# Modulated block with pooling, gated linear attention and a mixture of experts

A Trainium2 kernel in raw Bass, and a series of changes to it. Each change is traced through the code, then its result is given.

The kernel runs one program per engine, ordered by counting semaphores. In a first phase the sync queue streams weight units through four `ring` slots, the tensor engine works through a list of jobs over eight PSUM banks, and the scalar and vector engines read those banks out, counted by `job_done`, `out_scalar` and `out_vector`. The expert phase handles 16 pairs of experts, 4 per trip, with eight `ring` slots whose loads are counted by `landed`. In each pair tokens are gathered by one-hot matmuls, sent through the up and down products and combined into `acc` by the vector engine, with further rounds when an expert has more than 64 tokens. A tail scales `acc`, adds the saved `x1`, adds the last pair's result, normalises and stores.

## The inputs

The reference program's inputs, by name, type and shape:

~~~text
x: float32 [1, 512, 1024]
c: float32 [1, 1024]
w_mod: float32 [1, 1024, 6144]
b_mod: float32 [1, 6144]
w_in: float32 [1, 1024, 2080]
w_pool: float32 [1, 4, 128, 128]
pool_scale: float32 [1, 512]
w_gk_up: float32 [1, 2, 16, 256]
b_gk: float32 [1, 2, 256]
gla_norm_g: float32 [1, 128]
w_out: float32 [1, 1024, 1024]
w_router: float32 [1024, 32]
b_router: float32 [32]
w1: float32 [1, 32, 1024, 512]
w3: float32 [1, 32, 1024, 512]
w2: float32 [1, 32, 512, 1024]
final_g: float32 [1024]
~~~

## The kernel

This version passes the check below. Parts that the changes do not touch are left out, as marked.

~~~python
from contextlib import ExitStack
import numpy as np
import concourse.bass as bass
from concourse import mybir
F32 = mybir.dt.float32
F32R = mybir.dt.float32r
BF16 = mybir.dt.bfloat16
I32 = mybir.dt.int32
ALU = mybir.AluOpType
ACT = mybir.ActivationFunctionType
AX_X = mybir.AxisListType.X
P = 128
D = 1024
S = 512
KD = D // P
NT = S // P
DG = 512
WINDOWS = (2, 4, 8, 16)
HEADS, DK, DV = 4, 64, 128
RANK = 16
CHUNK = 64
NCH = S // CHUNK
GATE_NORM = 16.0
E_N, G_N, EPG = 32, 4, 8
DFF = 512
KF = DFF // P
EPS = 1e-6
CAP = 64
PAIRS = E_N // 2
ROUNDS = S // CAP
UNIT = 4096
SLOTS = 8
PRE_SLOTS = 4
UPP = 6
PPI = 4
ITERS = PAIRS // PPI
EXTRA_STEPS = 14
EXTRA_UP = 6
EXTRA_AHEAD = EXTRA_STEPS - EXTRA_UP + 1
A_AHEAD = Y_AHEAD = 2
SC = dict(c=(0, 8), bmod=(8, 24), pscale=(24, 28), bgk=(28, 32), ng=(32, 33), eps=(33, 34))
SC_N = 34
CP = dict(ident=(0, 128), iota=(128, 192), off=(192, 200))
CP_N = 200
CT = dict(reset=(0, 512), ones=(512, 640), sel=(640, 768), lower=(768, 896), fold=(896, 928))
CT_N = 928
CM_N = 256
CE_N = 2 * 26
# ... lines 49 to 55 left out
POOL_AT, POOL_N, EDGE_N = pool_offsets()
# ... lines 57 to 81 left out
JOBS = ([f"mr{i}" for i in range(4)] + ["mcol"] + [f"xT{k}" for k in range(KD)]
# ... lines 83 to 93 left out
JOB = {n: i for i, n in enumerate(JOBS)}
assert len(JOB) == len(JOBS)
STREAM = (["m0", "m1", "m2", "m3", "u", "qk", "v", "g"] + [f"m{i}" for i in range(4, 12)] + ["wo0", "wo1"])
SU = {n: i for i, n in enumerate(STREAM)}
PRE_UNITS = len(STREAM)
SPLIT = ["u", "qk", "v", "g", "wo0", "wo1"]
DEPTH = 4
LAST_JOB = ["u3", "k1", "v3", "g3", "wo03", "wo13"]
OUT_SCALAR = ([f"mr{i}" for i in range(4)] + [f"xT{k}" for k in range(KD)]
# ... lines 103 to 108 left out
OUT_VECTOR = (["mcol"] + [f"v{i}" for i in range(4)] + [f"mb{i}" for i in range(4, 8)]
# ... lines 110 to 114 left out
PRE_USES = [len(range(i, PRE_UNITS, PRE_SLOTS)) if i < PRE_SLOTS else 0 for i in range(SLOTS)]
def build(nc, A, out, g2_row, x1_row):
    ctx = ExitStack()
    with ctx:
        def sb(name, shape, dt=F32):
            return ctx.enter_context(nc.sbuf_tensor(name, shape, dt))
        def sem(name):
            return ctx.enter_context(nc.semaphore(name))
# ... lines 123 to 132 left out
        YA = SLOTS * UNIT + 4 * UNIT
# ... lines 134 to 164 left out
        def take(n):
            at[0] += n
            assert at[0] <= 960
            return keep[:, at[0] - n:at[0]]
# ... lines 169 to 242 left out
        bank = [ctx.enter_context(nc.psum_tensor(f"bank{i}", [P, 512], F32)) for i in range(8)]
        def sems(names):
            return [sem(n) for n in names.split()]
        landed = [sem(f"landed{i}") for i in range(SLOTS)]
        x_in = [sem(f"x_in{t}") for t in range(NT)]
        cols_in, ident_in, keep_in, tmp_in, small_in, wr_in, bias_in = sems(
            "cols_in ident_in keep_in tmp_in small_in wr_in bias_in")
        job_done, out_scalar, out_vector = sems("job_done out_scalar out_vector")
        vector_chain, pool_chain = sems("vector_chain pool_chain")
        cs_ready, cb_ready, ssq_ready, std_ready, xn_ready = sems("cs_ready cb_ready ssq_ready std_ready xn_ready")
        h_parts, wr_parts, w_hi_ready, w_lo_ready, chunk_used = sems("h_parts wr_parts w_hi_ready w_lo_ready chunk_used")
        cat_hi_ready, cat_lo_ready, h2_hi_ready, h2_lo_ready, x1_saved = sems(
            "cat_hi_ready cat_lo_ready h2_hi_ready h2_lo_ready x1_saved")
        pads_zero, pooled, neg_abs, gate_exp, softplus, b_ready = sems("pads_zero pooled neg_abs gate_exp softplus b_ready")
        exp_ready, qe_ready, kd_ready, att_zero = sems("exp_ready qe_ready kd_ready att_zero")
        ss_done, ss_root, rst_ready, cat_ready, scaled, h2_ready, lgt_done, lgt_out, chosen, routed = sems(
            "ss_done ss_root rst_ready cat_ready scaled h2_ready lgt_done lgt_out chosen routed")
        g2_saved, moe_init = sems("g2_saved moe_init")
        rank_cols, p_ready, gath, rows_ready, turned, xg_ready, pt_psum, pt_ready, w_ready = sems(
            "rank_cols onehot_ready gathered rows_ready turned xg_ready pt_psum pt_ready w_ready")
        a_done, sil_ready, hid_ready, t_done, hidt_ready = sems(
            "up_done sil_ready hid_ready hid_transposed hidt_ready")
        y_done, yh_ready, yl_ready, c_done, acc_done = sems("down_done yh_ready yl_ready combined acc_done")
        extra, extra_vector, extra_c = sems("extra_step extra_vector extra_combined")
        fin_add, end_pool = sems("fin_add end_pool")
        end_ready, tail_in, fin_mul, fin_ssq, fin_std, fin_rec, fin, stored = sems(
            "end_ready tail_in fin_mul fin_ssq fin_std fin_rec fin stored")
        block = ctx.enter_context(nc.Block())
        w_mod, w_in, w_out = A["w_mod"][0], A["w_in"][0], A["w_out"][0]
        def rows(w):
            return w.rearrange("(k p) n -> p k n", p=P)
        def unit(slot, k):
            return ring[:, slot, :].rearrange("p (k n) -> p k n", k=k)
# ... lines 276 to 283 left out
            i = dict(u=0, qk=1, v=2, g=3)[name]
            return rows(w_in)[:, :, i * 512:(i + 1) * 512]
        s0 = (UPP * (PAIRS - 1) - 2) % SLOTS
        assert s0 + 1 < SLOTS
        tail_x = ring[:, s0, :].rearrange("p (t n) -> p t n", t=NT)
        tail_g2, tail_fg = ring[:, s0 + 1, 0:D], ring[:, s0 + 1, D:2 * D]
        w1_r = A["w1"][0].rearrange("e (k p) n -> p e k n", p=P)
        w3_r = A["w3"][0].rearrange("e (k p) n -> p e k n", p=P)
        w2_r = A["w2"][0].rearrange("e (k p) n -> p e k n", p=P)
        def landed_at(n, it):
            slot = n % SLOTS
            return 16 * (PRE_USES[slot] + n // SLOTS + 1) + 16 * 3 * it
        def further_rounds(eng, p, extra_round):
            most = eng.value_load(count_i[0:1, bass.ds(p, 1)], min_val=0, max_val=S)
            with eng.If(most > CAP):
                extra_round(1)
                with eng.If(most > 2 * CAP):
                    with eng.Fori(2, ROUNDS) as r:
                        with eng.If(most > r * CAP):
                            extra_round(r)
        def used_up(eng, n):
            name = STREAM[n]
            if name in SPLIT:
                count = KD * (SPLIT.index(name) + 1)
                eng.wait_ge(w_hi_ready, count)
                eng.wait_ge(w_lo_ready, count)
            else:
                eng.wait_ge(job_done, JOB["mr" + name[1:]] + 1)
        @block.sync
        def _(sp):
            x_r = A["x"][0].rearrange("(t p) n -> p t n", p=P)
            sp.dma_start(cols, A["cols"]).then_inc(cols_in, 16)
            for t in range(NT):
                sp.dma_start(x1[:, t, :], x_r[:, t, :]).then_inc(x_in[t], 16)
            for n in range(PRE_UNITS):
                slot = n % PRE_SLOTS
                if n >= PRE_SLOTS:
                    used_up(sp, n - PRE_SLOTS)
                sp.dma_start(unit(slot, KD), pre_source(n)).then_inc(landed[slot], 16)
            def expert_unit(n, it):
                slot = n % SLOTS
                pair, k = n // UPP, n % UPP
                e = 2 * (PPI * it + pair) + k % 2
                w, kk = ((w1_r, KD), (w3_r, KD), (w2_r, KF))[k // 2]
                src = w[:, bass.ds(e, 1), :, :].rearrange("p e k n -> p (e k) n")
                sp.dma_start(unit(slot, kk), src).then_inc(landed[slot], 16)
            for n in range(SLOTS):
                if n < PRE_SLOTS:
                    used_up(sp, [m for m in range(PRE_UNITS) if m % PRE_SLOTS == n][-1])
                elif n == PRE_SLOTS:
                    sp.wait_ge(job_done, JOB["wo13"] + 1)
                    sp.wait_ge(g2_saved, 16)
                elif n == 6:
                    sp.wait_ge(routed, 1)
                    sp.wait_ge(job_done, len(JOBS))
                    sp.wait_ge(out_vector, len(OUT_VECTOR))
                expert_unit(n, 0)
            per = UPP * PPI
            extra_n = sp.alloc_register("sp_extra_rounds")
            sp.reg_mov(extra_n, 0)
            def slot_used_up(n, it):
                pair, k = (n - SLOTS) // UPP, (n - SLOTS) % UPP
                p = PPI * it + pair
                if k == 0:
                    further_rounds(sp, p, lambda r: sp.reg_add(extra_n, extra_n, 1))
                    rounds = sp.snap(extra_n)
                    sp.wait_ge(a_done, 2 * p + (1 + A_AHEAD))
                    sp.wait_ge(extra, rounds * EXTRA_STEPS + 1)
                elif k < 4:
                    sp.wait_ge(a_done, 2 * p + (1 + k // 2 + A_AHEAD))
                else:
                    sp.wait_ge(y_done, 2 * p + (2 + Y_AHEAD))
            with sp.Fori(0, ITERS - 1) as it:
                for n in range(SLOTS, SLOTS + per):
                    slot_used_up(n, it)
                    expert_unit(n, it)
            for n in range(SLOTS, per):
                slot_used_up(n, ITERS - 1)
                expert_unit(n, ITERS - 1)
            sp.wait_ge(x1_saved, 16)
            sp.wait_ge(y_done, 2 * (PAIRS - 1) + Y_AHEAD)
            sp.dma_start(tail_g2, g2_row.to_broadcast([P, D])).then_inc(tail_in, 16)
            sp.dma_start(tail_x, x1_row.rearrange("(t p) n -> p t n", p=P)).then_inc(tail_in, 16)
            sp.dma_start(tail_fg, A["final_g"].rearrange("(a n) -> a n", a=1).to_broadcast([P, D])).then_inc(tail_in, 16)
            out_r = out[0].rearrange("(t p) n -> p t n", p=P)
            for t in range(NT):
                sp.wait_ge(fin, t + 1)
                sp.dma_start(out_r[:, t, :], acc[:, t, :]).then_inc(stored, 16)
            sp.wait_ge(stored, 16 * NT)
        def full(eng, name):
            eng.wait_ge(job_done, JOB[name] + 1)
            return bank[JOB[name] % 8]
        def read_out(eng, name):
            if name in OUT_SCALAR:
                eng.wait_ge(out_scalar, OUT_SCALAR.index(name) + 1)
            else:
                eng.wait_ge(out_vector, OUT_VECTOR.index(name) + 1)
        def partial_bank(t):
            return bank[JOB[f"hT{t // 2}{t % 2}"] % 8]
        @block.tensor
        def _(pe):
            mm = nc.tensor.matmul
            todo = iter(JOBS)
            def start(name):
                assert next(todo) == name, name
                j = JOB[name]
                if j >= 8:
                    read_out(pe, JOBS[j - 8])
                return bank[j % 8]
            def slot_in(name, k=KD):
                n = SU[name]
                pe.wait_ge(landed[n % PRE_SLOTS], 16 * (n // PRE_SLOTS + 1))
                return unit(n % PRE_SLOTS, k)
# ... lines 397 to 549 left out
            def cat_parts(k):
                pe.wait_ge(cat_hi_ready, k + 1)
                pe.wait_ge(cat_lo_ready, k + 1)
# ... lines 553 to 572 left out
            def logits(t):
                pe.wait_ge(lgt_out, t + 1)
                return mm(lg[:, t * E_N:(t + 1) * E_N], logits_t[:, t * P:(t + 1) * P], fold, start=True, stop=True)
# ... lines 576 to 601 left out
            last.then_inc(job_done, 1)
            pe.wait_ge(out_vector, len(OUT_VECTOR))
            pe.wait_ge(out_scalar, len(OUT_SCALAR))
            A1, A3, TB, Y0, Y1, G0, G1, CA = bank
            SUM_BANKS = (TB, CA, Y0, Y1)
# ... lines 607 to 617 left out
            def turn_rows(rows_, done=None):
                for k in range(KD):
                    g = (G0, G1)[k // 4]
                    last = nc.tensor.transpose(g[:, (k % 4) * P:(k % 4 + 1) * P], rows_[:, k * P:(k + 1) * P], ident)
                    if done is not None and k % 4 == 3:
                        last.then_inc(done, 1)
                return last
# ... lines 625 to 654 left out
            def combine(p, pt, groups, last=False):
                for g in groups:
                    if g == 0:
                        pe.wait_ge(yh_ready, 2 * p + 2)
                        pe.wait_ge(yl_ready, 2 * p + 2)
                        pe.wait_ge(pt_ready, p + (1 if last else 2))
                        pe.wait_ge(hidt_ready, p + 1)
                    elif g >= 4:
                        pe.wait_ge(acc_done, 8 * p + (g - 3))
                    combine_group(g, pt, SUM_BANKS[g % 4]).then_inc(c_done, 1)
            def next_gather(q, first=False):
                pe.wait_ge(p_ready, q + 1)
                if not first:
                    pe.wait_ge(xg_ready, 2 * q)
                gather(gath)
                if not first:
                    pe.wait_ge(acc_done, 8 * q)
                    pe.wait_ge(sil_ready, q)
                slots_to_partitions().then_inc(pt_psum, 1)
            def next_turn(q):
                pe.wait_ge(rows_ready, 2 * q + 2)
                turn_rows(xg_rows, turned)
            pe.wait_ge(moe_init, 3)
            next_gather(0, first=True)
            next_turn(0)
            def pair(it, j, last_pair=False):
                p = it * PPI + j
                n0 = UPP * j
                pe.wait_ge(xg_ready, 2 * p + 2)
                pe.wait_ge(w_ready, p + 1)
                for w in range(2):
                    if w == 1:
                        pe.wait_ge(hid_ready, p + 1)
                    for e in range(2):
                        n = n0 + 2 * w + e
                        pe.wait_ge(landed[n % SLOTS], landed_at(n, it))
                    up_product(n0, xg[:, j % 2], w).then_inc(a_done, 1)
                    combine(p, (j + 1) % 2, range(4 * w, 4 * w + 4))
                def extra_round(r):
                    done = pe.snap(extra_n)
                    b0 = done * EXTRA_STEPS + EXTRA_AHEAD
                    pe.wait_ge(hid_ready, p + 2)
                    pe.wait_ge(acc_done, 8 * p + 8)
                    for e in range(2):
                        n = n0 + 4 + e
                        pe.wait_ge(landed[n % SLOTS], landed_at(n, it))
                    pe.wait_ge(extra, b0 + 1)
                    gather()
                    slots_to_partitions().then_inc(extra, 1)
                    pe.wait_ge(extra, b0 + 3)
                    turn_rows(extra_rows).then_inc(extra, 1)
                    pe.wait_ge(extra, b0 + 5)
                    up_product(n0, xg[:, (j + 1) % 2], 0)
                    up_product(n0, xg[:, (j + 1) % 2], 1).then_inc(extra, 1)
                    pe.wait_ge(extra, b0 + 8)
                    for k in range(KF):
                        last = nc.tensor.transpose(TB[:, k * P:(k + 1) * P], hid_x[:, k * P:(k + 1) * P], ident)
                    last.then_inc(extra, 1)
                    pe.wait_ge(extra, b0 + 10)
                    down_half(n0, 0)
                    down_half(n0, 1).then_inc(extra, 1)
                    pe.wait_ge(extra, b0 + 13)
                    for g in range(8):
                        last = combine_group(g, (j + 1) % 2, bank[g])
                        if g % 2:
                            last.then_inc(extra_c, 1)
                    pe.wait_ge(extra, b0 + EXTRA_STEPS)
                    pe.reg_add(extra_n, extra_n, 1)
                further_rounds(pe, p, extra_round)
                pe.wait_ge(hid_ready, p + 2)
                pe.wait_ge(acc_done, 8 * p + 5)
                for k in range(KF):
                    last = nc.tensor.transpose(TB[:, k * P:(k + 1) * P], hid[:, k * P:(k + 1) * P], ident)
                last.then_inc(t_done, 1)
                if not last_pair:
                    next_gather(p + 1)
                pe.wait_ge(hidt_ready, p + 2)
                for e in range(2):
                    n = n0 + 4 + e
                    pe.wait_ge(landed[n % SLOTS], landed_at(n, it))
                pe.wait_ge(acc_done, 8 * p + 8)
                down_half(n0, 0).then_inc(y_done, 1)
                if not last_pair:
                    next_turn(p + 1)
                down_half(n0, 1).then_inc(y_done, 1)
# ... lines 740 to 744 left out
            combine(PAIRS, (PAIRS + 1) % 2, range(8), last=True)
        def part_free(eng, c):
            if c >= DEPTH:
                u, k = divmod(c - DEPTH, KD)
                if k < KD - 1:
                    eng.wait_ge(chunk_used, (KD - 1) * u + k + 1)
                else:
                    eng.wait_ge(job_done, JOB[LAST_JOB[u]] + 1)
        def raw_chunk(c):
            slot = SU[SPLIT[c // KD]] % PRE_SLOTS
            return unit(slot, KD)[:, c % KD, :]
        @block.scalar
        def _(act):
# ... lines 758 to 762 left out
            for t in range(NT):
                act.wait_ge(x_in[t], 16)
                a(xn[:, t, :], x1[:, t, :], ACT.Square, accum_out=ssq[:, t:t + 1]).then_inc(ssq_ready, 1)
            act.wait_ge(ssq_ready, NT)
            a(rstd, ssq, ACT.Sqrt, bias=col["eps"], scale=1.0 / D).then_inc(std_ready, 1)
            for i in range(4):
                b = full(act, f"mr{i}")
                nc.scalar.copy(modr[:, i * 512:(i + 1) * 512], b[:, :]).then_inc(out_scalar, 1)
            act.dma_start(wr_raw, A["wr"]).then_inc(wr_in, 16)
            act.dma_start(wup.rearrange("p d c -> p (d c)"), A["wup"]).then_inc(small_in, 16)
# ... lines 773 to 823 left out
            for h in range(HEADS):
                b = full(act, f"g{h}")
                a(g_s[:, h, :], b[:, :], ACT.Silu).then_inc(out_scalar, 1)
            act.wait_ge(b_ready, 4)
            def decays(i):
# ... lines 829 to 833 left out
            def mod_part(i):
                b = full(act, f"mr{i}")
                if i >= 6:
                    act.wait_ge(job_done, JOB[f"mb{i - 2}"] + 1)
                nc.scalar.copy(mrow[:, i % 2, :], b[:, :]).then_inc(out_scalar, 1)
            for i in range(4):
                decays(i)
                mod_part(4 + i)
            for i in range(4):
                b = full(act, f"kdt{i // 2}{i % 2}")
                if i == 0:
                    act.wait_ge(kd_ready, 4)
                nc.scalar.copy(kdtok[:, i // 2, i % 2, :, :].rearrange("p t c -> p (t c)"), b[:, :]).then_inc(out_scalar, 1)
            for i in range(8, 12):
                mod_part(i)
            def high_cat(k):
                nc.scalar.copy(cat_hi[k // 4][:, k % 4, :], cat[:, k, :]).then_inc(cat_hi_ready, 1)
            read_out(act, "yp3")
            act.wait_ge(job_done, JOB["upd111"] + 1)
            for k in range(4):
                high_cat(k)
            act.wait_ge(job_done, JOB["mb11"] + 1)
            act.wait_ge(g2_saved, 16)
            high_parts(32, 36)
            for h in range(HEADS):
                b = full(act, f"o{h}")
                a(cat[:, 4 + h, :], b[:, :], ACT.Copy, scale=col["ng"])
                a(sq[:, h, :], b[:, :], ACT.Square).then_inc(out_scalar, 1)
            act.wait_ge(ss_done, 1)
            a(rst, bank[JOB["rb3"] % 8][:, :], ACT.Sqrt, bias=col["eps"], scale=1.0 / DV).then_inc(ss_root, 1)
            for k in range(4, KD):
                high_parts(4 * KD + k, 4 * KD + k + 1)
# ... lines 866 to 868 left out
            for t in range(NT):
                read_out(act, f"wo1{t}")
                a(h2[:, t, :], x1[:, t, :], ACT.Square, accum_out=ssq[:, t:t + 1]).then_inc(ssq_ready, 1)
                act.wait_ge(ssq_ready, NT + t + 1)
                a(rstd[:, t:t + 1], ssq[:, t:t + 1], ACT.Sqrt, bias=col["eps"], scale=1.0 / D).then_inc(std_ready, 1)
            act.wait_ge(job_done, JOB["wo13"] + 1)
            def partial_sums(t):
                act.wait_ge(lgt_done, t + 1)
                c = slice(t * P, (t + 1) * P)
                nc.scalar.copy(logits_t[:, c], partial_bank(t)[:, 0:P]).then_inc(lgt_out, 1)
            for t in range(NT):
                for hf in range(2):
                    b = full(act, f"hT{t}{hf}")
                    dst = h2t[:, 4 * hf:4 * hf + 4, t * P:(t + 1) * P]
                    nc.scalar.copy(dst, b[:, :].rearrange("p (k t) -> p k t", k=4)).then_inc(out_scalar, 1)
                if t > 0:
                    partial_sums(t - 1)
# ... lines 886 to 888 left out
            b = full(act, "lg")
            a(rt_s.rearrange("p t e -> p (t e)"), b[:, 0:NT * E_N], ACT.Sigmoid).then_inc(out_scalar, 1)
            nc.scalar.copy(h2_hi[:, NT - 1, :], h2[:, NT - 1, :]).then_inc(h2_hi_ready, 1)
            A1, A3, TB, Y0, Y1, G0, G1, CA = bank
# ... lines 893 to 901 left out
            def take_turned(buf, hf):
                return nc.scalar.copy(xg[:, buf, 4 * hf:4 * hf + 4, :].rearrange("p k s -> p (k s)"), (G0, G1)[hf][:, :])
            def gathered(q, buf, first=False):
                take_rows(xg_rows, rows_ready, 2 * q + 1)
                act.wait_ge(pt_psum, q + 1)
                if not first:
                    act.wait_ge(c_done, 8 * q)
                nc.scalar.copy(slot_tok[:, buf, :], CA[:, :]).then_inc(pt_ready, 1)
                if not first:
                    act.wait_ge(yl_ready, 2 * q)
                nc.scalar.copy(w_slot[:, buf:buf + 1], A1[:, 0:1]).then_inc(w_ready, 1)
            def turned_rows(q, buf, first=False):
                if not first:
                    act.wait_ge(a_done, 2 * q)
                for hf in range(2):
                    act.wait_ge(turned, 2 * q + hf + 1)
                    take_turned(buf, hf).then_inc(xg_ready, 1)
            def take_down(buf, hf):
                return a(y_hi[:, hf * 512:(hf + 1) * 512], (Y0, Y1)[hf][:, :], ACT.Copy, scale=w_slot[:, buf:buf + 1])
            act.wait_ge(moe_init, 3)
            gathered(0, 0, first=True)
            turned_rows(0, 0, first=True)
            def pair(it, j, last_pair=False):
                p = it * PPI + j
                act.wait_ge(a_done, 2 * p + 1 + A_AHEAD)
                act.wait_ge(hid_ready, p + 1)
                a(sil, A1[:, :], ACT.Silu).then_inc(sil_ready, 1)
                def extra_round(r):
                    done = act.snap(extra_n)
                    b0 = done * EXTRA_STEPS + EXTRA_AHEAD
                    nb = (j + 1) % 2
                    act.wait_ge(extra, b0 + 2)
                    take_rows(extra_rows, None)
                    nc.scalar.copy(slot_tok[:, nb, :], CA[:, :])
                    nc.scalar.copy(w_slot[:, nb:nb + 1], A1[:, 0:1]).then_inc(extra, 1)
                    act.wait_ge(extra, b0 + 4)
                    take_turned(nb, 0)
                    take_turned(nb, 1).then_inc(extra, 1)
                    act.wait_ge(extra, b0 + 6)
                    a(sil, A1[:, :], ACT.Silu).then_inc(extra, 1)
                    act.wait_ge(extra, b0 + 9)
                    nc.scalar.copy(hid_t.rearrange("p k s -> p (k s)"), TB[:, :]).then_inc(extra, 1)
                    act.wait_ge(extra, b0 + 11)
                    take_down(nb, 0)
                    take_down(nb, 1).then_inc(extra, 1)
                    act.reg_add(extra_n, extra_n, 1)
                further_rounds(act, p, extra_round)
                act.wait_ge(t_done, p + 1)
                act.wait_ge(y_done, 2 * p + Y_AHEAD)
                nc.scalar.copy(hid_t.rearrange("p k s -> p (k s)"), TB[:, :]).then_inc(hidt_ready, 1)
                if last_pair:
                    act.wait_ge(c_done, 8 * p + 8)
                    for hf in range(2):
                        c = slice(hf * 512, (hf + 1) * 512)
                        act.wait_ge(end_ready, hf + 1)
                        nc.scalar.copy(y_hi[:, c], y_end[:, c]).then_inc(yh_ready, 1)
                    return
                gathered(p + 1, (j + 1) % 2)
                act.wait_ge(y_done, 2 * p + 1 + Y_AHEAD)
                take_down(j % 2, 0).then_inc(yh_ready, 1)
                turned_rows(p + 1, (j + 1) % 2)
                act.wait_ge(y_done, 2 * p + 2 + Y_AHEAD)
                take_down(j % 2, 1).then_inc(yh_ready, 1)
# ... lines 965 to 969 left out
            for t in range(NT):
                act.wait_ge(acc_done, 8 * PAIRS + 2 * t + 2)
                a(x1[:, t, :], acc[:, t, :], ACT.Square, accum_out=ssq[:, t:t + 1]).then_inc(fin_ssq, 1)
                act.wait_ge(fin_ssq, t + 1)
                a(rstd[:, t:t + 1], ssq[:, t:t + 1], ACT.Sqrt, bias=col["eps"], scale=1.0 / D).then_inc(fin_std, 1)
        @block.vector
        def _(dve):
            v = nc.vector
            n_chain = [0]
            def link(ins):
                n_chain[0] += 1
                ins.then_inc(vector_chain, 1)
                dve.wait_ge(vector_chain, n_chain[0])
# ... lines 983 to 986 left out
            for t in range(NT):
                v.tensor_scalar(xn[:, t, :], x1[:, t, :], rstd[:, t:t + 1], None, ALU.mult).then_inc(xn_ready, 1)
            b = full(dve, "mcol")
            link(v.tensor_tensor(modc, b[:, 0:16], col["bmod"], ALU.add))
            v.tensor_scalar(modc[:, 8:16], modc[:, 8:16], 1.0, None, ALU.add).then_inc(out_vector, 1)
            def low_weights(c0, c1):
                for c in range(c0, c1):
# ... lines 994 to 1008 left out
            for i in range(4):
                read_out(dve, f"gk{i}")
                y, t = la[:, i // 2, i % 2, :], bb[:, i // 2, i % 2, :]
                v.scalar_tensor_tensor(t, y, -1.0, y, ALU.mult, ALU.min).then_inc(neg_abs, 1)
            low_weights(20, 24)
            dve.wait_ge(tmp_in, 16)
# ... lines 1015 to 1076 left out
                    def upd(n):
                        bk = bank[JOB[f"upd{d}{pr}{n % 2}"] % 8]
                        return bk[:, (n // 2) * P:(n // 2 + 1) * P]
# ... lines 1080 to 1093 left out
            def low_cat(k):
                dve.wait_ge(cat_hi_ready, k + 1)
                v.tensor_tensor(cat_lo[k // 4][:, k % 4, :], cat[:, k, :], cat_hi[k // 4][:, k % 4, :].bitcast(F32),
                                ALU.subtract).then_inc(cat_lo_ready, 1)
# ... lines 1098 to 1103 left out
            for h in range(HEADS):
# ... lines 1105 to 1107 left out
                read_out(dve, f"rb{h}")
                v.tensor_tensor(o_, o_, g_s[:, h, :], ALU.mult).then_inc(cat_ready, 1)
                low_weights(4 * KD + 4 + h, 4 * KD + 5 + h)
                low_cat(4 + h)
            low_weights(40, 44)
            def residual(hf, t):
                b = full(dve, f"wo{hf}{t}")
                c = slice(hf * 512, (hf + 1) * 512)
                return v.tensor_tensor(x1[:, t, c], x1[:, t, c], b[:, :], ALU.add).then_inc(out_vector, 1)
            for t in range(NT):
                residual(0, t)
# ... lines 1119 to 1121 left out
            for t in range(NT):
                dve.wait_ge(std_ready, 2 + t)
                link(v.reciprocal(rstd[:, t:t + 1], rstd[:, t:t + 1]))
                link(v.scalar_tensor_tensor(h2[:, t, :], x1[:, t, :], rstd[:, t:t + 1], sc2b, ALU.mult, ALU.mult))
                v.tensor_tensor(h2[:, t, :], h2[:, t, :], sh2b, ALU.add).then_inc(h2_ready, 1)
            dve.wait_ge(keep_in, 48)
            read_out(dve, "lg")
# ... lines 1129 to 1162 left out
            v.scalar_tensor_tensor(rankm[:, :, 0:E_N], b[:, 0:NT * E_N].rearrange("p (t e) -> p t e", t=NT), 1.0, rt_a,
                                   ALU.add, ALU.mult).then_inc(out_vector, 1)
            read_out(dve, "rk")
            link(v.tensor_scalar(rankm[:, :, 0:E_N], rankm[:, :, 0:E_N], -1.0, None, ALU.add))
            link(v.memset(rankm[:, :, E_N:E_N + 2], -1.0))
            link(v.memset(gwt[:, :, E_N:E_N + 2], 0.0))
            b = full(dve, "cnt")
            v.tensor_reduce(count_f, b[:, 0:E_N].rearrange("p (a e) -> p a e", e=2), AX_X, ALU.max).then_inc(out_vector, 1)
            read_out(dve, "cnt")
            v.tensor_copy(count_i, count_f).then_inc(routed, 1)
            A1, A3, TB, Y0, Y1, G0, G1, CA = bank
            SUM_BANKS = (TB, CA, Y0, Y1)
# ... lines 1175 to 1177 left out
            def one_hot(q, off, cols_ready, cols_count):
                v.tensor_scalar(rank_pair, rankm[:, :, bass.ds(2 * q, 2)], off, None, ALU.add).then_inc(cols_ready, 1)
                v.tensor_copy(gw_pair, gwt[:, :, bass.ds(2 * q, 2)])
                dve.wait_ge(cols_ready, cols_count)
                return v.tensor_tensor(onehot_t[:, :, :].rearrange("p t (e s) -> p (t e) s", e=2),
                                       rank_pair.rearrange("p t e -> p (t e)").unsqueeze(2).to_broadcast([P, NT * 2, CAP]),
                                       iota8, ALU.is_equal)
            def low_part(buf, hf):
                c = slice(hf * 512, (hf + 1) * 512)
                return v.scalar_tensor_tensor(y_lo[:, c], (Y0, Y1)[hf][:, :], w_slot[:, buf:buf + 1], y_hi[:, c].bitcast(F32),
                                              ALU.mult, ALU.subtract)
            def add_group(g, bk):
                t, hf = g // 2, g % 2
                c = slice(hf * 512, (hf + 1) * 512)
                return v.tensor_tensor(acc[:, t, c], acc[:, t, c], bk[:, :], ALU.add)
            def add_up(p, groups):
                for g in groups:
                    dve.wait_ge(c_done, 8 * p + g + 1)
                    add_group(g, SUM_BANKS[g % 4]).then_inc(acc_done, 1)
            for s_, n_ in ((a_done, A_AHEAD), (y_done, Y_AHEAD), (hid_ready, 1), (hidt_ready, 1), (pt_ready, 1),
                           (yh_ready, 2), (yl_ready, 2), (extra, EXTRA_AHEAD)):
                dve.sem_inc(s_, n_)
            dve.wait_ge(routed, 1)
            dve.wait_ge(job_done, len(JOBS))
            dve.wait_ge(out_scalar, len(OUT_SCALAR))
            dve.sem_inc(moe_init, 1)
            one_hot(0, 0.0, rank_cols, 1).then_inc(p_ready, 1)
            dve.wait_ge(moe_init, 3)
            def at_the_end(p, j):
                dve.wait_ge(tail_in, 48)
                dve.wait_ge(acc_done, 8 * p + 8)
                for t in range(2):
                    v.tensor_tensor(acc[:, t, :], acc[:, t, :], tail_g2, ALU.mult).then_inc(fin_mul, 1)
                for t in range(2):
                    dve.wait_ge(fin_mul, t + 1)
                    v.tensor_tensor(acc[:, t, :], acc[:, t, :], tail_x[:, t, :], ALU.add).then_inc(fin_add, 1)
                dve.wait_ge(w_ready, p + 1)
                for hf in range(2):
                    c = slice(hf * 512, (hf + 1) * 512)
                    dve.wait_ge(y_done, 2 * p + 1 + hf + Y_AHEAD)
                    v.scalar_tensor_tensor(y_end[:, c], (Y0, Y1)[hf][:, :], w_slot[:, j % 2:j % 2 + 1], tail_g2[:, c],
                                           ALU.mult, ALU.mult).then_inc(end_ready, 1)
                for hf in range(2):
                    c = slice(hf * 512, (hf + 1) * 512)
                    dve.wait_ge(yh_ready, 2 * p + 3 + hf)
                    v.tensor_tensor(y_lo[:, c], y_end[:, c], y_hi[:, c].bitcast(F32), ALU.subtract).then_inc(yl_ready, 1)
                dve.wait_ge(fin_add, 2)
            def pair(it, j, last_pair=False):
                p = it * PPI + j
                if not last_pair:
                    dve.wait_ge(pt_psum, p + 1)
                    one_hot(p + 1, 0.0, rank_cols, p + 2).then_inc(p_ready, 1)
                add_up(p, range(4))
                dve.wait_ge(a_done, 2 * p + 2 + A_AHEAD)
                dve.wait_ge(sil_ready, p + 1)
                v.tensor_tensor(hid, sil, A3[:, :], ALU.mult).then_inc(hid_ready, 1)
                add_up(p, range(4, 8))
                def extra_round(r):
                    done = dve.snap(extra_n)
                    b0 = done * EXTRA_STEPS + EXTRA_AHEAD
                    nb = (j + 1) % 2
                    dve.wait_ge(p_ready, p + (1 if last_pair else 2))
                    dve.wait_ge(pt_psum, p + 1)
                    off = offs[:, r:r + 1] if isinstance(r, int) else offs[:, bass.ds(r, 1)]
                    one_hot(p, off, extra_vector, 2 * done + 1).then_inc(extra, 1)
                    dve.wait_ge(extra, b0 + 7)
                    v.tensor_tensor(hid_x, sil, A3[:, :], ALU.mult).then_inc(extra, 1)
                    dve.wait_ge(extra, b0 + 12)
                    low_part(nb, 0)
                    low_part(nb, 1).then_inc(extra, 1)
                    for g in range(8):
                        if g % 2 == 0:
                            dve.wait_ge(extra_c, done * 4 + (g // 2 + 1))
                        ins = add_group(g, bank[g])
                    if last_pair:
                        ins.then_inc(extra, 1)
                        dve.sem_inc(extra_vector, 1)
                    else:
                        one_hot(p + 1, 0.0, extra_vector, 2 * done + 2).then_inc(extra, 1)
                    dve.wait_ge(extra, b0 + EXTRA_STEPS)
                    dve.reg_add(extra_n, extra_n, 1)
                further_rounds(dve, p, extra_round)
                if last_pair:
                    at_the_end(p, j)
                    return
                for hf in range(2):
                    dve.wait_ge(yh_ready, 2 * p + 3 + hf)
                    low_part(j % 2, hf).then_inc(yl_ready, 1)
            with dve.Fori(0, ITERS - 1) as it:
                for j in range(PPI):
                    pair(it, j)
            for j in range(PPI):
                pair(ITERS - 1, j, j == PPI - 1)
            for g in range(8):
                dve.wait_ge(c_done, 8 * PAIRS + g + 1)
                if g >= 4:
                    dve.wait_ge(end_pool, g // 2 - 1)
                ins = add_group(g, SUM_BANKS[g % 4])
                ins.then_inc(acc_done, 1)
            for t in range(NT):
                dve.wait_ge(fin_std, t + 1)
                v.reciprocal(rstd[:, t:t + 1], rstd[:, t:t + 1]).then_inc(fin_rec, 1)
                dve.wait_ge(fin_rec, t + 1)
                v.scalar_tensor_tensor(acc[:, t, :], acc[:, t, :], rstd[:, t:t + 1], tail_fg,
                                       ALU.mult, ALU.mult).then_inc(fin, 1)
        @block.gpsimd
        def _(pool):
            g_ = nc.gpsimd
            n_chain = [0]
            def link(ins):
                n_chain[0] += 1
                ins.then_inc(pool_chain, 1)
                pool.wait_ge(pool_chain, n_chain[0])
            pool.wait_ge(job_done, JOB["mcol"] + 1)
            g_.memset(up, 0.0).then_inc(pads_zero, 1)
            pool.wait_ge(tmp_in, 16)
            for g, w in enumerate(WINDOWS):
                o, left, ed = POOL_AT[g]
# ... lines 1296 to 1308 left out
                link(g_.tensor_scalar(src[:, 0:S], src[:, 0:S], 1.0 / w, None, ALU.mult))
                g_.tensor_tensor(u, src[:, 0:S], u, ALU.subtract).then_inc(pooled, 1)
                pool.wait_ge(pooled, g + 1)
            pool.wait_ge(job_done, JOB["g3"] + 1)
            pool.dma_start(bias_b, A["b_mod"][:, 2 * D:6 * D].to_broadcast([P, 4 * D])).then_inc(bias_in, 16)
            pool.wait_ge(qe_ready, 4)
            g_.memset(scr[:, 0:2048], 0.0).then_inc(att_zero, 1)
            def with_g1(c0, c1):
                for c in range(c0, c1):
                    if c % KD == 0:
                        n = SU[SPLIT[c // KD]]
                        pool.wait_ge(landed[n % PRE_SLOTS], 16 * (n // PRE_SLOTS + 1))
                    hf = c // KD - 4
                    w = raw_chunk(c)
                    g_.tensor_tensor(w, w, g1b[:, hf * 512:(hf + 1) * 512], ALU.mult).then_inc(scaled, 1)
            read_out(pool, "mb5")
            with_g1(4 * KD, 4 * KD + 6)
            read_out(pool, "mb11")
            pool.dma_start(g2_row, g2row).then_inc(g2_saved, 16)
            with_g1(4 * KD + 6, 6 * KD)
            read_out(pool, "wo13")
            pool.dma_start(x1_row.rearrange("(t p) n -> p t n", p=P), x1[:, :, :]).then_inc(x1_saved, 16)
            pool.wait_ge(h2_ready, NT)
            g_.memset(y_hi[:, :].bitcast(F32), 0.0)
            g_.memset(y_lo[:, :].bitcast(F32), 0.0)
            g_.memset(slot_tok[:, 1, :].bitcast(F32), 0.0)
            pool.wait_ge(x1_saved, 16)
            for t in range(NT):
                pool.wait_ge(h2_hi_ready, t + 1)
                g_.tensor_tensor(h2_lo[:, t, :], h2[:, t, :], h2_hi[:, t, :].bitcast(F32), ALU.subtract).then_inc(h2_lo_ready, 1)
            pool.wait_ge(h2_lo_ready, NT)
            pool.wait_ge(job_done, JOB["hT31"] + 1)
            g_.memset(mid[:, :], 0.0).then_inc(moe_init, 2)
            pool.wait_ge(tail_in, 48)
            pool.wait_ge(fin_mul, 1)
            for t in range(2, NT):
                link(g_.tensor_tensor(acc[:, t, :], acc[:, t, :], tail_g2, ALU.mult))
                g_.tensor_tensor(acc[:, t, :], acc[:, t, :], tail_x[:, t, :], ALU.add).then_inc(end_pool, 1)
def kernel(**inputs):
    import numpy as _np
    import concourse.bacc as _bacc
    from concourse import mybir as _mybir
    from concourse.bass_utils import run_bass_kernel_spmd as _run
    f32 = _np.float32
    z = {k: _np.asarray(v) for k, v in inputs.items()}
    cp, ct, cm, i32 = constants()
    def columns(v):
        return v.reshape(-1, P).T
    arrays = {n: z[n] for n in ("x", "w_mod", "w_in", "w_out", "w1", "w3", "w2", "b_mod", "b_router", "final_g")}
    arrays["cols"] = _np.concatenate([columns(z["c"][0]), columns(z["b_mod"][0, :2 * D]), columns(z["pool_scale"][0]),
                                      columns(z["b_gk"][0].reshape(-1)), columns(z["gla_norm_g"][0]),
                                      _np.full((P, 1), EPS, f32)], 1)
    wr = _np.zeros((P, KD, P), f32)
    wr[:, :, :2 * RANK] = z["w_in"][0][:, 2048:].reshape(KD, P, 2 * RANK).transpose(1, 0, 2)
    arrays["wr"] = wr.reshape(P, -1)
    arrays["wrt"] = z["w_router"].reshape(KD, P, E_N).transpose(1, 0, 2).reshape(P, -1)
    arrays["wpool"] = z["w_pool"][0].transpose(1, 0, 2).reshape(P, -1)
    wup = _np.zeros((2 * RANK, 2, HEADS * DK), f32)
    wup[:RANK, 0], wup[RANK:, 1] = z["w_gk_up"][0, 0], z["w_gk_up"][0, 1]
    arrays["wup"] = wup.reshape(2 * RANK, -1)
    arrays.update(const_keep=cp, const_tmp=ct, masks=cm, iota32=i32)
    nc = _bacc.Bacc("TRN2", target_bir_lowering=False, num_devices=1)
    A = {}
    for n in arrays:
        arrays[n] = _np.ascontiguousarray(arrays[n])
        A[n] = nc.dram_tensor(f"in_{n}", arrays[n].shape, _mybir.dt.from_np(arrays[n].dtype), kind="ExternalInput").ap()
    out = nc.dram_tensor("out_0", (1, S, D), F32, kind="ExternalOutput").ap()
    g2_row = nc.dram_tensor("g2_row", (1, D), F32, kind="Internal").ap()
    x1_row = nc.dram_tensor("x1_rows", (S, D), F32, kind="Internal").ap()
    build(nc, A, out, g2_row, x1_row)
    r = _run(nc, [{f"in_{n}": a for n, a in arrays.items()}], core_ids=[0])
    return r.results[0]["out_0"]
~~~

## The check

Each version is built for the chip and then run in the instruction-level simulator with its race detector on. The run must end, and the outputs must be finite and agree with the reference within bounds. A version can fail by a data race (a PSUM bank conflict among them), a semaphore race, a deadlock, NaN or inf, wrong values, a read of memory that it has not written, or a refusal by the build. The simulator fills memory that was never written with NaN and refuses most reads of bytes that still belong to an earlier tile.

## Change 1, to the kernel above

~~~diff
--- before.py
+++ after.py
@@ -1206,11 +1206,11 @@
             def at_the_end(p, j):
                 dve.wait_ge(tail_in, 48)
                 dve.wait_ge(acc_done, 8 * p + 8)
-                for t in range(2):
+                for t in range(NT):
                     v.tensor_tensor(acc[:, t, :], acc[:, t, :], tail_g2, ALU.mult).then_inc(fin_mul, 1)
-                for t in range(2):
+                for t in range(NT):
                     dve.wait_ge(fin_mul, t + 1)
-                    v.tensor_tensor(acc[:, t, :], acc[:, t, :], tail_x[:, t, :], ALU.add).then_inc(fin_add, 1)
+                    v.tensor_tensor(acc[:, t, :], acc[:, t, :], tail_x[:, t, :], ALU.add)
                 dve.wait_ge(w_ready, p + 1)
                 for hf in range(2):
                     c = slice(hf * 512, (hf + 1) * 512)
@@ -1221,7 +1221,6 @@
                     c = slice(hf * 512, (hf + 1) * 512)
                     dve.wait_ge(yh_ready, 2 * p + 3 + hf)
                     v.tensor_tensor(y_lo[:, c], y_end[:, c], y_hi[:, c].bitcast(F32), ALU.subtract).then_inc(yl_ready, 1)
-                dve.wait_ge(fin_add, 2)
             def pair(it, j, last_pair=False):
                 p = it * PPI + j
                 if not last_pair:
@@ -1270,8 +1269,6 @@
                 pair(ITERS - 1, j, j == PPI - 1)
             for g in range(8):
                 dve.wait_ge(c_done, 8 * PAIRS + g + 1)
-                if g >= 4:
-                    dve.wait_ge(end_pool, g // 2 - 1)
                 ins = add_group(g, SUM_BANKS[g % 4])
                 ins.then_inc(acc_done, 1)
             for t in range(NT):
@@ -1339,11 +1336,6 @@
             pool.wait_ge(h2_lo_ready, NT)
             pool.wait_ge(job_done, JOB["hT31"] + 1)
             g_.memset(mid[:, :], 0.0).then_inc(moe_init, 2)
-            pool.wait_ge(tail_in, 48)
-            pool.wait_ge(fin_mul, 1)
-            for t in range(2, NT):
-                link(g_.tensor_tensor(acc[:, t, :], acc[:, t, :], tail_g2, ALU.mult))
-                g_.tensor_tensor(acc[:, t, :], acc[:, t, :], tail_x[:, t, :], ALU.add).then_inc(end_pool, 1)
 def kernel(**inputs):
     import numpy as _np
     import concourse.bacc as _bacc
~~~

The change moves the closing multiply by `tail_g2` and add of `tail_x` for `acc` rows 2 and 3 from GpSimd to the vector engine, and drops the `fin_add` and `end_pool` signals and waits. Two things are to be checked: whether each `tail_x` add has completed before the last `add_group` loop reads `acc`, and whether each row's multiply follows every earlier accumulation into `acc`.

The four `tail_x` adds now carry no increment. Behind them on the vector queue stand the two `y_end` instructions, each with `.then_inc(end_ready, 1)`. The scalar engine waits `end_ready` before it raises `yh_ready`, and the vector engine waits `yh_ready` at 33 and 34 before its two `y_lo` subtractions. The closing `combine(PAIRS, ...)` waits `yl_ready` at `2 * p + 2`, which is 34: 2 granted at the start plus 2 for each of 16 pairs, those subtractions being the last two. Only then does `c_done` pass 128, which the final `add_group` loop needs. The Trainium skill's VectorE page says one intervening instruction removes a stale same-engine read; four intervene here, with waits. The adds are complete.

The multiplies follow `dve.wait_ge(acc_done, 8 * p + 8)`, 128 for `p` at 15, and `add_up` raises `acc_done` 8 times in each of 16 pairs. In the last pair an overflow round ends on `extra` at `b0 + EXTRA_STEPS`, raised by its last `add_group`. `fin_mul` at `t + 1` separates each row's multiply from its add, so both places hold.

Verdict: it passes the check.

Result: the version passed the check.

## Change 2, to the kernel above

~~~diff
--- before.py
+++ after.py
@@ -674,7 +674,8 @@
             def next_turn(q):
                 pe.wait_ge(rows_ready, 2 * q + 2)
                 turn_rows(xg_rows, turned)
-            pe.wait_ge(moe_init, 3)
+            pe.wait_ge(moe_init, 1)
+            pe.wait_ge(h2_lo_ready, NT)
             next_gather(0, first=True)
             next_turn(0)
             def pair(it, j, last_pair=False):
~~~

The change lets the tensor engine enter the expert phase on `moe_init` at 1 plus `h2_lo_ready` at `NT`, instead of `moe_init` at 3. Two things are to be checked: whether `moe_init` at 1 implies that the vector engine's own `sem_inc` on it has run, and whether `h2_lo_ready` at `NT` orders GpSimd's memsets of `y_hi`, `y_lo` and `slot_tok` before the tensor engine's reads.

`moe_init` is raised in two places. The vector engine runs `dve.sem_inc(moe_init, 1)` after its waits on `routed`, `job_done` and `out_scalar`. GpSimd adds 2 with `g_.memset(mid[:, :], 0.0).then_inc(moe_init, 2)`, after its waits on `h2_lo_ready` and on `job_done` for `hT31`, a job from before the expert phase. Neither update waits for the other, and GpSimd's update waits for nothing that follows the tensor engine's wait. A count of 1 can therefore come from the vector engine, or be passed by GpSimd's 2 alone. Only 3 proves both, so `pe.wait_ge(moe_init, 1)` does not identify the vector engine's update. That is a semaphore race.

The memsets of `y_hi`, `y_lo` and `slot_tok` precede the four subtractions that raise `h2_lo_ready`. Each GpSimd core takes its share of instructions in order, so `NT` does cover them, but that wait orders nothing about `moe_init`. The printed lines show no harm to a chip: `next_gather` still waits `p_ready`, which `one_hot` raises behind the `sem_inc`, and the vector engine still waits for 3.

Verdict: it fails with a semaphore race.

Result: the version failed with a semaphore race.

~~~text
SemaphoreRace: Pool (I-9152) increments semaphore 160:moe_init from 1 to 3 and is not ordered after PE (I-1970)'s wait for it >= 1, which can be met by DVE (I-7417) (incremented it to 1) and also by this update: on hardware the wait may pass after either.
~~~

## Change 3, to the kernel above

~~~diff
--- before.py
+++ after.py
@@ -918,7 +918,7 @@
                     take_turned(buf, hf).then_inc(xg_ready, 1)
             def take_down(buf, hf):
                 return a(y_hi[:, hf * 512:(hf + 1) * 512], (Y0, Y1)[hf][:, :], ACT.Copy, scale=w_slot[:, buf:buf + 1])
-            act.wait_ge(moe_init, 3)
+            act.wait_ge(moe_init, 1)
             gathered(0, 0, first=True)
             turned_rows(0, 0, first=True)
             def pair(it, j, last_pair=False):
~~~

The change lowers the scalar engine's wait before `gathered(0, 0, first=True)` from `moe_init` at 3 to `moe_init` at 1. Two things are to be checked: whether the wait is sound whichever of the two increments of `moe_init` arrives first, and whether the scalar engine's later accesses, such as writes to `slot_tok` and `y_hi`, stay ordered behind GpSimd's memsets through the tensor engine's signals.

Two updates reach `moe_init`: `dve.sem_inc(moe_init, 1)`, and GpSimd's `g_.memset(mid[:, :], 0.0).then_inc(moe_init, 2)`. The vector engine gets to its update through `routed`, `job_done` at `len(JOBS)` and `out_scalar`; GpSimd gets to its own through `h2_lo_ready` at `NT` and `job_done` for `hT31`. Neither waits for the other, and GpSimd waits for no signal that the scalar engine gives after `act.wait_ge(moe_init, 1)`. If the vector engine is first, the count 1 passes the wait; if GpSimd is first, the count 2 passes it. The wait names no single update and GpSimd's increment is not ordered behind it, so it is a semaphore race.

In `gathered` the copy into `slot_tok[:, buf, :]` follows `act.wait_ge(pt_psum, q + 1)`. The tensor engine raises `pt_psum` behind its own `pe.wait_ge(moe_init, 3)`, and GpSimd's memsets of `y_hi` and `slot_tok` stand before the `mid` memset on its queue. `take_down` writes `y_hi` later on the scalar queue. These accesses stay ordered, so a chip would not be harmed through them; the count is what breaks.

Verdict: it fails with a semaphore race.

Result: the version failed with a semaphore race.

~~~text
SemaphoreRace: Pool (I-9151) increments semaphore 160:moe_init from 1 to 3 and is not ordered after Activation (I-5919)'s wait for it >= 1, which can be met by DVE (I-7416) (incremented it to 1) and also by this update: on hardware the wait may pass after either.
~~~

## Change 4, to the kernel above

~~~diff
--- before.py
+++ after.py
@@ -293,6 +293,14 @@
         def landed_at(n, it):
             slot = n % SLOTS
             return 16 * (PRE_USES[slot] + n // SLOTS + 1) + 16 * 3 * it
+        def full(eng, name):
+            eng.wait_ge(job_done, JOB[name] + 1)
+            return bank[JOB[name] % 8]
+        def read_out(eng, name):
+            if name in OUT_SCALAR:
+                eng.wait_ge(out_scalar, OUT_SCALAR.index(name) + 1)
+            else:
+                eng.wait_ge(out_vector, OUT_VECTOR.index(name) + 1)
         def further_rounds(eng, p, extra_round):
             most = eng.value_load(count_i[0:1, bass.ds(p, 1)], min_val=0, max_val=S)
             with eng.If(most > CAP):
@@ -327,7 +335,7 @@
                 w, kk = ((w1_r, KD), (w3_r, KD), (w2_r, KF))[k // 2]
                 src = w[:, bass.ds(e, 1), :, :].rearrange("p e k n -> p (e k) n")
                 sp.dma_start(unit(slot, kk), src).then_inc(landed[slot], 16)
-            for n in range(SLOTS):
+            for n in (2, 3, 0, 1, 4, 5, 6, 7):
                 if n < PRE_SLOTS:
                     used_up(sp, [m for m in range(PRE_UNITS) if m % PRE_SLOTS == n][-1])
                 elif n == PRE_SLOTS:
~~~

The change issues the first expert loads in slot order 2, 3, 0, 1, 4 to 7, and defines `full` and `read_out` earlier as well. Two things are to be checked: whether `used_up` for `m10` and `m11` covers every last read of `ring` slots 2 and 3, and whether each wait on `landed` still identifies the load it is meant for.

The stream has 18 units, and slot 2 receives units 2, 6, 10 and 14: `m2`, `v`, `m6`, `m10`. Slot 3 receives `m3`, `g`, `m7`, `m11`. Each load from unit 4 on waits `used_up(sp, n - PRE_SLOTS)`, so unit 10 came only after `v` had reached 24 on `w_hi_ready` and `w_lo_ready`, and unit 14 after job `mr6`. `raw_chunk` reaches slot 2 only for `v` and slot 3 only for `g`. What is left in the slots is `m10` and `m11`, guarded by `job_done` past `mr10` and `mr11`; matmuls complete in program order by the Trainium skill's TensorE page. The waits for `wo0` and `wo1` guard slots 0 and 1 and still precede those loads.

Each slot has its own `landed` semaphore. Slot 2 stands at 64 after four loads and `landed_at(2, 0)` is 80; slot 0 stands at 80 after five and needs 96. Order between slots alters no count. Units 14 to 17 are issued before this loop, so the earlier waits close no circle, and the rebound `full` and `read_out` have identical bodies.

Verdict: it passes the check.

Result: the version passed the check.
